# A change to a kernel

A Trainium2 kernel in raw Bass. Each change is traced through the code before it is run; then its result is given, and at the end why.

## The inputs

From the reference program:

~~~python
D_MODEL = 1024
BATCH = 1
SEQ = 256
DEPTH = 1
N_Q_HEADS = 8
N_KV_HEADS = 2
HEAD_DIM = 64
WINDOW = 128
ATTN_BLOCK = WINDOW
ROPE_THETA = 10000.0
MLSTM_HEADS = 4
MLSTM_HEAD_DIM = 128
MLSTM_CHUNK = 64
CONV_WIDTH = 4
D_FF = -(-8 * D_MODEL // (3 * 256)) * 256
NORM_EPS = 1e-6
ATTN_Q_WIDTH = N_Q_HEADS * HEAD_DIM
ATTN_KV_WIDTH = N_KV_HEADS * HEAD_DIM
MLSTM_WIDTH = MLSTM_HEADS * MLSTM_HEAD_DIM
IN_SPLIT_SIZES = (ATTN_Q_WIDTH, ATTN_KV_WIDTH, ATTN_KV_WIDTH,
                  MLSTM_WIDTH, MLSTM_WIDTH, MLSTM_WIDTH, MLSTM_WIDTH,
                  MLSTM_HEADS, MLSTM_HEADS, D_MODEL, D_MODEL)
IN_WIDTH = sum(IN_SPLIT_SIZES)
MIX_A = D_MODEL // 2
MIX_B = D_MODEL - MIX_A
CHUNK = 128
A_GROUPS = 4
A_GROUP_DIM = MIX_A // A_GROUPS
B_HEAD_DIM = 64
B_HEADS = MIX_B // B_HEAD_DIM
LORA_W = 64
LORA_A = 64
LORA_G = 160
RWKV_COLS = 3 * MIX_B + LORA_W + LORA_A + LORA_G
IN_COLS = 2 * MIX_A + RWKV_COLS
ALPHA = (2 * DEPTH) ** 0.25
BETA = (8 * DEPTH) ** -0.25
def setup_inputs(seed=0):
    out = dict(first_inputs(seed))
    for name, value in second_inputs(seed + 1).items():
        if name != "x":
            out[name + "_2"] = value
    return out
def setup_inputs(seed=0):
    import zlib
    import numpy as np
    out = dict(_drawn_inputs(seed))
    spreads = {}
    factors = {'conv_b': 8.0,
     'attn_sinks': 8.0,
     'mlstm_norm_w': 3.187,
     'g_post_ffn': 2.826,
     'emb_ln_b_2': 2.793,
     'b_ada_2': 4.908,
     'sg_ln_g_2': 29.749,
     'sg_ln_b_2': 64.0,
     'b_s_2': 6.971,
     'w_up_2': 8.0,
     'a0_2': 8.0,
     'a_up_2': 2.899,
     'k_k_2': 23.105,
     'k_a_2': 7.474,
     'r_k_2': 2.978,
     'lnx_g_2': 27.967,
     'lnx_b_2': 64.0,
     'ln1_b_2': 2.819,
     'ln2_b_2': 2.906}
    for name, (base, spread) in spreads.items():
        noise = np.random.default_rng([zlib.crc32(name.encode()), seed]).standard_normal(out[name].shape)
        drawn = base * np.exp(spread * noise) if base else spread * noise
        out[name] = __import__('jax').numpy.asarray(drawn.astype(out[name].dtype))
    for name, factor in factors.items():
        out[name] = (out[name] * factor).astype(out[name].dtype)
    return out
~~~

## The kernel

This version passes the check below. Parts that the changes do not touch are left out, as marked.

~~~python
import math
import numpy as np
import concourse.bass as bass
from concourse import mybir
from contextlib import ExitStack
S = 256
D = 1024
P = 128
MT = S // P
KT = D // P
FF = 2816
FT = FF // P
HQ, HG, DH = 8, 2, 64
HM, DM = 4, 128
L = 64
NCH = S // L
SLOT = 4 * 520
RAW = 3
HL = 2
NEG = -1e30
EPS = 1e-6
LN_EPS = 1e-5
GN_EPS = 64e-5
ALPHA = 2 ** 0.25
# ... lines 25 to 28 left out
ROUND = 12582912.0
SIN_MAX = 3.1415925
CONST = {}
# ... lines 32 to 37 left out
CONST_N = _at
# ... lines 39 to 42 left out
    def put(name, v):
        a, b = CONST[name]
        c[:, a:b] = v
# ... lines 46 to 74 left out
def first_rows(rows):
    at, out = 0, {}
    for name, n in rows:
        out[name] = (at, at + n)
        at += n
    return out, at
def stream():
    head = ["c0", "c1", "c2", "c3", "o_if", "qm", "km", "c4", "vm", "c5", "qa", "c6", "kva", "c7", "g0", "c8", "g1",
            "c9", "g2", "g3", "ba0", "ba1", "bm0", "bm1", "wo0", "wo1"]
    first = [x for j in range(FT // 2) for x in ([f"ff{j}"] + ([f"c{9 + j}"] if 1 <= j <= 10 else []))]
    middle = ["dn1", "pu", "pv", "r", "k", "v", "lora", "c20", "c21", "wo2", "wo3"]
    second = [x for j in range(FT // 2) for x in ([f"gf{j}"] + ([f"c{18 + j}"] if j in (4, 5) else []))]
    count = lambda n: {"b": 1, "d": 11}.get(n[0], 1 if n == "kva" else 2)
    return [(n, count(n)) for n in head + first + middle + second + ["dn2"]]
PIECES = [(0, 512 * i) for i in (0, 1, 2, 3, 6, 7, 8, 9, 4, 5, 10, 11)] + \
         [(1, 512 * i) for i in (0, 1, 2, 3, 6, 7, 8, 9, 4, 5, 10, 11)]
GATES = (8, 9, 10, 11, 20, 21, 22, 23)
ITEMS = stream()
def build(nc, A, out):
    fp = mybir.dt.float32
    ALU = mybir.AluOpType
    ACT = mybir.ActivationFunctionType
    AX = mybir.AxisListType.X
    ctx = ExitStack()
    with ctx:
        sems = {}
        def sem(name):
            if name not in sems:
                sems[name] = ctx.enter_context(nc.semaphore(name))
            return sems[name]
        def sb(name, shape):
            return ctx.enter_context(nc.sbuf_tensor(name, shape, fp))
        fr = mybir.dt.float32r
        ARENA = 20496
# ... lines 109 to 111 left out
        def rounded(name, at, shape):
            return nc.alloc_sbuf_tensor_at(name, [P] + shape, fr, offset=arena_at + 4 * at)
# ... lines 114 to 116 left out
        whi = ctx.enter_context(nc.sbuf_tensor("whi", [P, HL, SLOT], fr))
        wlo = ctx.enter_context(nc.sbuf_tensor("wlo", [P, HL, SLOT], fr))
# ... lines 119 to 135 left out
        posi = ctx.enter_context(nc.sbuf_tensor("posi", [P, MT], mybir.dt.int32))
        def C(name):
            a, b = CONST[name]
            return cst[:, a:b]
        ident = C("ident")
        def region(at, n):
            assert at + n <= ARENA, (at, n)
            return arena[:, at:at + n]
        pos = [0]
        def take(n):
            pos[0] += n
            return region(pos[0] - n, n)
# ... lines 148 to 211 left out
        bank = [ctx.enter_context(nc.psum_tensor(f"bank{i}", [P, 512], fp)) for i in range(8)]
        def wsrc(w, r0, nk, c0, n):
            return w[0, r0:r0 + nk * P, c0:c0 + n].rearrange("(k p) n -> p k n", p=P)
        def cut(buf, i, nk, n):
            return buf[:, i, 0:nk * n].rearrange("p (k n) -> p k n", k=nk)
        IN1 = {"o_if": (2304, 520), "qm": (768, 512), "km": (1280, 512), "vm": (1792, 512), "qa": (0, 512),
               "kva": (512, 256), "g0": (2824, 512), "g1": (3336, 512), "g2": (3848, 512), "g3": (4360, 512)}
        IN2 = {"pu": (0, 512), "pv": (512, 512), "r": (1024, 512), "k": (1536, 512), "v": (2048, 512),
               "lora": (2560, 288)}
        def sources(name):
            if name in IN1 or name in IN2:
                w, (c0, n) = (A["w_in"], IN1[name]) if name in IN1 else (A["w_in_2"], IN2[name])
                nk = 8 if name == "kva" else 4
                return [(nk, n, [(wsrc(w, P * k, nk, c0, n), 0, n)]) for k in range(0, 8, nk)]
            if name[0] == "c":
                i, c0 = PIECES[int(name[1:])]
                w = (A["w_ada"], A["w_ada_2"])[i][0, :, c0:c0 + 512].rearrange("(p k) n -> p k n", k=8)
                return [(4, 512, [(w[:, k:k + 4, :], 0, 512)]) for k in (0, 4)]
            if name[0] == "b":
                w = A["w_branch_attn"] if name[1] == "a" else A["w_branch_mlstm"]
                return [(4, 512, [(wsrc(w, 0, 4, 512 * int(name[2]), 512), 0, 512)])]
            if name[:2] == "wo":
                n = int(name[2])
                w = (A["w_out"], A["w_out_2"])[n // 2]
                return [(4, 512, [(wsrc(w, P * k, 4, 512 * (n % 2), 512), 0, 512)]) for k in (0, 4)]
            if name[:2] == "ff":
                c0 = 256 * int(name[2:])
                return [(4, 512, [(wsrc(A["w_ffn_gate"], P * k, 4, c0, 256), 0, 256),
                                  (wsrc(A["w_ffn_up"], P * k, 4, c0, 256), 256, 512)]) for k in (0, 4)]
            if name[:2] == "gf":
                c0 = 256 * int(name[2:])
                return [(4, 512, [(wsrc(A["w_ffn_in_2"], P * k, 4, c0, 256), 0, 256),
                                  (wsrc(A["w_ffn_in_2"], P * k, 4, FF + c0, 256), 256, 512)]) for k in (0, 4)]
            w = A["w_ffn_down"] if name == "dn1" else A["w_ffn_out_2"]
            return [(2, 1024, [(wsrc(w, P * k, 2, 0, 1024), 0, 1024)]) for k in range(0, FT, 2)]
        place, order, split_n, pairs = {}, [], 0, 0
        total = [0] * RAW
        for name, n in ITEMS:
            pair = None
            if name[0] != "d":
                pair = pairs
                pairs += 1
            blocks = sources(name)
            assert len(blocks) == n, name
            first = split_n
            for i, (nk, width, parts) in enumerate(blocks):
                b = len(order)
                total[b % RAW] += 16 * len(parts)
                split = None
                if name[0] != "c":
                    split = split_n
                    split_n += 1
                order.append((name, i, nk, width, parts, total[b % RAW], split))
            place[name] = (pair, first, split_n)
        at_block = {}
        for b, o in enumerate(order):
            at_block.setdefault(o[0], []).append(b)
        block = ctx.enter_context(nc.Block())
        @block.sync
        def _(sp):
            sp.dma_start(xt[:, :, :], A["x"][0].rearrange("(m p) n -> p m n", p=P)).then_inc(sem("x_in"), 16)
            for b, (_, _, nk, width, parts, _, _) in enumerate(order):
                if b >= RAW:
                    sp.wait_ge(sem("block_ready"), b - RAW + 1)
                for src, a, z in parts:
                    sp.dma_start(cut(raw, b % RAW, nk, width)[:, :, a:z], src).then_inc(sem(f"raw{b % RAW}_in"), 16)
            for m in range(MT):
                sp.wait_ge(sem("y_out"), m + 1)
                sp.dma_start(out[0, m * P:(m + 1) * P, :], xt[:, m, :]).then_inc(sem("out_stored"), 16)
            sp.wait_ge(sem("out_stored"), 16 * MT)
        @block.gpsimd
        def _(pool):
            pool.memset(conv_in[:, :, 0:3], 0.0).then_inc(sem("pads"), 1)
            pool.memset(vaug[:, :, :, 128:129], 1.0).then_inc(sem("pads"), 1)
            pool.memset(cstate[:, 0, :, :], 0.0).then_inc(sem("pads"), 1)
            pool.memset(resets[0:4, 0, :], 1.0).then_inc(sem("pads"), 1)
            pool.memset(resets[0:4, 1, :], 0.0).then_inc(sem("pads"), 1)
            pool.wait_ge(sem("pads"), 5)
            pool.memset(resets[0:4, 0, :].rearrange("p (c n) -> p c n", c=NCH)[:, :, 0:1], 0.0).then_inc(sem("pads"), 1)
            pool.memset(resets[0:4, 1, :].rearrange("p (c n) -> p c n", c=NCH)[:, :, 0:1], NEG).then_inc(sem("pads"), 1)
            def start_piece(a):
                i, c0 = PIECES[a]
                if a >= 2:
                    pool.wait_ge(sem("piece_done"), a - 1)
                pool.memset(acc[:, a % 2, :], 0.0).then_inc(sem("acc_zero"), 1)
                pool.wait_ge(sem("acc_zero"), a + 1)
                pool.dma_start(acc[0:1, a % 2, :], (A["b_ada"], A["b_ada_2"])[i][0:1, c0:c0 + 512])\
                    .then_inc(sem(f"acc{a % 2}_started"), 16)
            def spread(dst, src, s):
                pool.dma_start(dst, src.partition_broadcast(P)).then_inc(s, 16)
            for a in range(2):
                start_piece(a)
            spread(bsm[:, 0:8], A["b_if"][0], sem("spread1"))
            spread(bsm[:, 8:16], A["attn_sinks"][0], sem("spread1"))
            spread(bcs[:, 0, :], A["mlstm_norm_w"][0], sem("spread1"))
            spread(bcs[:, 1, :], A["sg_ln_g_2"][0], sem("spread1"))
            spread(bcs[:, 2, :], A["sg_ln_b_2"][0], sem("spread1"))
            spread(bc[:, 0, :], A["g_post_mix"][0], sem("spread1"))
            spread(bc[:, 1, :], A["g_post_ffn"][0], sem("spread1"))
            for a in range(2, 10):
                start_piece(a)
            pool.wait_ge(sem("h_ready"), 4)
            spread(bc[:, 2, :], A["emb_ln_g_2"], sem("spread2"))
            spread(bc[:, 3, :], A["emb_ln_b_2"], sem("spread2"))
            for a in range(10, 22):
                start_piece(a)
            pool.wait_ge(sem("emb_done"), 2)
            pool.dma_start(lup[0:64, :], A["w_up_2"][0]).then_inc(sem("lora_in"), 16)
            pool.dma_start(lup[64:128, :], A["a_up_2"][0]).then_inc(sem("lora_in"), 16)
            pool.dma_start(gu0, A["g_up_2"][0, 0:128, :]).then_inc(sem("lora_in"), 16)
            pool.dma_start(gu1[96:128, :], A["g_up_2"][0, 128:160, :]).then_inc(sem("lora_in"), 16)
            pool.dma_start(wsr, A["w_s_2"][0].rearrange("g t s -> t g s")).then_inc(sem("ws_in"), 16)
            pool.memset(praw[:, :, 0:1], 0.0).then_inc(sem("pads2"), 1)
            pool.wait_ge(sem("h_ready"), 6)
            pool.memset(ms, 0.0).then_inc(sem("pads2"), 1)
            pool.memset(reset, 1.0).then_inc(sem("pads2"), 1)
            pool.wait_ge(sem("pads2"), 3)
            pool.memset(reset.rearrange("p (q n) -> p q n", q=16)[:, :, 0:1], 0.0).then_inc(sem("pads2"), 1)
            for a in range(22, 24):
                start_piece(a)
            pool.wait_ge(sem("yb_ready"), 1)
            spread(bc[:, 0, :], A["ln1_g_2"][0], sem("spread3"))
            spread(bc[:, 1, :], A["ln1_b_2"][0], sem("spread3"))
            spread(bc[:, 2, :], A["ln2_g_2"][0], sem("spread3"))
            spread(bc[:, 3, :], A["ln2_b_2"][0], sem("spread3"))
        def flat(name):
            a = A[name]
            if name == "conv_w":
                return a[0].rearrange("j (t p) -> (j t) p", p=P)
            if name == "b_s_2":
                return a[0]
            if name == "r_k_2":
                return a[0].rearrange("(t h) n -> t (h n)", h=2)
            return a[0].rearrange("(t p) -> t p", p=P)
        @block.scalar
        def _(act):
            chain = [0]
            def step(ins):
                chain[0] += 1
                ins.then_inc(sem("act_chain"), 1)
                act.wait_ge(sem("act_chain"), chain[0])
            def item(name):
                pair, _, z = place[name]
                act.wait_ge(sem("blocks_done"), z)
                return bank[2 * (pair % 2)], bank[2 * (pair % 2) + 1]
            def freed(name, ins):
                ins.then_inc(sem(f"pair{place[name][0] % 2}_free"), 1)
            act.dma_start(cst[:, :], A["const"]).then_inc(sem("const_in"), 16)
            act.dma_start(cc[:, 0, :], A["c"][0].rearrange("(p k) -> p k", k=8)).then_inc(sem("c_in"), 16)
# ... lines 361 to 372 left out
            def split(name):
                for b in at_block[name]:
                    _, _, nk, width, _, count, g = order[b]
                    act.wait_ge(sem(f"raw{b % RAW}_in"), count)
                    if g >= HL:
                        act.wait_ge(sem("blocks_done"), g - HL + 1)
                    act.activation(whi[:, g % HL, 0:nk * width], raw[:, b % RAW, 0:nk * width], ACT.Copy)\
                       .then_inc(sem("hi_ready"), 1)
            def scale_h(u):
                g = gain[:, u, :]
                sh = modT[:, u // 2, (24 if u % 2 else 0):(32 if u % 2 else 8)]
                act.wait_ge(sem("gain_ready"), u + 1)
                for k in range(4):
                    act.wait_ge(sem("hx_turned"), 4 * u + k // 2 + 1)
                    act.activation(hx[:, k, :], bank[4 + k // 2][:, 256 * (k % 2):256 * (k % 2) + 256], ACT.Identity,
                                   bias=sh[:, k:k + 1], scale=g[:, k:k + 1]).then_inc(sem("hx_scaled"), 1)
            def branch_gates(n):
                for h, b in enumerate(item(f"g{n}")):
                    ins = act.activation(gT[:, 4 * n + 2 * h:4 * n + 2 * h + 2, :],
                                         b[:, :].rearrange("p (t n) -> p t n", t=2), ACT.Sigmoid)
                    ins.then_inc(sem("gT_ready"), 1) if h == 0 else freed(f"g{n}", ins)
            act.wait_ge(sem("x_in"), 16)
            for m in range(MT):
# ... lines 396 to 405 left out
            split("qm")
            b0, b1 = item("o_if")
            act.activation(osig[:, 0, :], b0[:, :], ACT.Sigmoid).then_inc(sem("osig_ready"), 1)
            freed("o_if", act.activation(osig[:, 1, :], b1[:, :], ACT.Sigmoid))
            split("km")
            for t0, name, nxt in ((0, "qm", "vm"), (4, "km", None)):
                for h, b in enumerate(item(name)):
                    act.wait_ge(sem("pads"), 1)
                    ins = act.activation(conv_in[:, t0 + 2 * h:t0 + 2 * h + 2, 3:259],
                                         b[:, :].rearrange("p (t n) -> p t n", t=2), ACT.Copy)
                    if h == 0:
                        ins.then_inc(sem("conv_raw"), 1)
                    else:
                        freed(name, ins)
                if nxt:
                    split(nxt)
# ... lines 422 to 429 left out
            for m, b in enumerate(item("vm")):
                ins = act.activation(vaug[:, m, :, 0:128], b[:, :].rearrange("p (h n) -> p h n", h=HM), ACT.Copy)
                ins.then_inc(sem("v_ready"), 1) if m == 0 else freed("vm", ins)
            split("qa")
            split("kva")
# ... lines 435 to 499 left out
            def std(n, a, z):
                act.wait_ge(sem("var_ready"), n)
                act.activation(st[:, a:z], st[:, a:z], ACT.Sqrt).then_inc(sem("std_ready"), 1)
# ... lines 503 to 531 left out
            feed_forward("ff", "dn1", 0)
            act.wait_ge(sem("blocks_done"), place["dn1"][2])
            for m in range(MT):
                for half in range(2):
# ... lines 536 to 542 left out
            for name, dst, nxt in (("pu", gu, "pv"), ("pv", gv, "r")):
                split(nxt)
                act.wait_ge(sem("h_ready"), 6)
                for m, b in enumerate(item(name)):
                    ins = act.activation(dst[:, m, :], b[:, :], ACT.Gelu_apprx_tanh)
                    ins.then_inc(sem("gelu_done"), 1) if m == 0 else freed(name, ins)
            act.wait_ge(sem("gvar_ready"), 1)
            act.activation(st[:, 132:134], st[:, 132:134], ACT.Sqrt).then_inc(sem("gstd_ready"), 1)
            act.wait_ge(sem("pads2"), 1)
            for t0, name, nxt in ((0, "r", "k"), (4, "k", "v"), (8, "v", "lora")):
                split(nxt)
                for h, b in enumerate(item(name)):
                    ins = act.activation(praw[:, t0 + 2 * h:t0 + 2 * h + 2, 1:257],
                                         b[:, :].rearrange("p (t n) -> p t n", t=2), ACT.Copy)
                    ins.then_inc(sem("praw_ready"), 1) if h == 0 else freed(name, ins)
            b0, b1 = item("lora")
            act.activation(praw[:, 12:14, 1:257], b0[:, :].rearrange("p (t n) -> p t n", t=2), ACT.Copy)\
               .then_inc(sem("praw_ready"), 1)
            freed("lora", act.activation(praw[:, 14, 1:257], b1[:, 0:256], ACT.Copy))
# ... lines 562 to 615 left out
        def _(dve):
            chain = [0]
            def step(ins):
                chain[0] += 1
                ins.then_inc(sem("dve_chain"), 1)
                dve.wait_ge(sem("dve_chain"), chain[0])
            def item(name):
                pair, _, z = place[name]
                dve.wait_ge(sem("blocks_done"), z)
                return bank[2 * (pair % 2)], bank[2 * (pair % 2) + 1]
            def freed(name, ins):
                ins.then_inc(sem(f"pair{place[name][0] % 2}_free"), 1)
            def bcast(ap, n):
                return ap.unsqueeze(len(ap.shape)).to_broadcast(list(ap.shape) + [n])
            TT = dve.tensor_tensor
            TS = dve.tensor_scalar
            STT = dve.scalar_tensor_tensor
# ... lines 633 to 635 left out
            def rms_rows(n):
                dve.wait_ge(sem("squares"), 2 * n + 2)
                step(TS(st[:, 2:4], st[:, 0:2], 1.0 / D, EPS, ALU.mult, ALU.add))
                step(dve.reciprocal(st[:, 2:4], st[:, 2:4]))
                dve.nop().then_inc(sem("var_ready"), 1)
# ... lines 641 to 655 left out
            step(TS(red[:, :, 1, :], ang[:, :, 1, :], 1 / (2 * math.pi), 0.25, ALU.mult, ALU.add))
            step(TS(red, red, ROUND, None, ALU.add))
            step(TS(red, red, ROUND, None, ALU.subtract))
            for piece in (TWO_PI_1, TWO_PI_2, TWO_PI_3):
                a2, r2 = (v.rearrange("p m f c -> p (m f c)") for v in (ang, red))
                step(STT(a2, r2, -piece, a2, ALU.mult, ALU.add))
            step(TS(ang[:, :, 1, :], ang[:, :, 1, :], math.pi / 2, None, ALU.add))
            TS(red, ang, SIN_MAX, -SIN_MAX, ALU.min, ALU.max).then_inc(sem("angles"), 1)
            def pair_wait(name):
                dve.wait_ge(sem(f"pair{place[name][0] % 2}_free"), place[name][0] // 2 + 1)
            def prepare(name):
                for b in at_block[name]:
                    _, i, nk, width, _, count, g = order[b]
                    if g is not None:
                        dve.wait_ge(sem("hi_ready"), g + 1)
                        TT(wlo[:, g % HL, 0:nk * width], raw[:, b % RAW, 0:nk * width],
                           whi[:, g % HL, 0:nk * width].bitcast(fp), ALU.subtract).then_inc(sem("block_ready"), 1)
                        continue
                    a = int(name[1:])
                    which = PIECES[a][0]
                    dve.wait_ge(sem(f"raw{b % RAW}_in"), count)
                    if i == 0:
                        dve.wait_ge(sem(f"acc{a % 2}_started"), 16 * (a // 2 + 1))
                        if a == 0:
                            dve.wait_ge(sem("c_in"), 32)
                        if a == 12:
                            dve.wait_ge(sem("cs_ready"), 1)
                    w = cut(raw, b % RAW, nk, width)
                    for k in range(4):
                        step(STT(acc[:, a % 2, :], w[:, k, :], cc[:, which, 4 * i + k:4 * i + k + 1],
                                 acc[:, a % 2, :], ALU.mult, ALU.add))
                    dve.nop().then_inc(sem("block_ready"), 1)
                    if i == 1:
                        dve.nop().then_inc(sem("acc_ready"), 1)
            def collect_piece(a, gpost=None):
                i, c0 = PIECES[a]
                dve.wait_ge(sem("piece_done"), a + 1)
                b0 = bank[2 * (place[f"c{a}"][0] % 2)]
                if a in GATES:
                    dst = gg[:, c0 % 1024:c0 % 1024 + 512]
                    ins = dve.tensor_copy(dst, b0[:, :]) if gpost is None else \
                        TT(dst, b0[:, :], gpost[:, c0 % 1024:c0 % 1024 + 512], ALU.mult)
                else:
                    ins = dve.tensor_copy(modT[:, i, c0 // P:c0 // P + 4], b0[:, 0:4])
                step(ins)
                dve.nop().then_inc(sem(f"pair{place[f'c{a}'][0] % 2}_free"), 1)
            def gains(u, g):
                i, c0 = u // 2, (32 if u % 2 else 8)
                sc = modT[:, i, c0:c0 + 8]
                step(TS(gain[:, u, :], sc, 1.0, None, ALU.add))
                if g is not None:
                    step(TT(gain[:, u, :], gain[:, u, :], g, ALU.mult))
                dve.nop().then_inc(sem("gain_ready"), 1)
            def scale_h(u):
                sh = modT[:, u // 2, (24 if u % 2 else 0):(32 if u % 2 else 8)]
                for k in range(4, 8):
                    dve.wait_ge(sem("hx_turned"), 4 * u + k // 2 + 1)
                    TS(hx[:, k, :], bank[4 + k // 2][:, 256 * (k % 2):256 * (k % 2) + 256], gain[:, u, k:k + 1],
                       sh[:, k:k + 1], ALU.mult, ALU.add).then_inc(sem("dve_chain"), 1)
                chain[0] += 4
                for n in range(2):
                    if n == 0:
                        dve.wait_ge(sem("hx_scaled"), 4 * u + 4)
                    else:
                        dve.wait_ge(sem("dve_chain"), chain[0])
                    t = slice(4 * n, 4 * n + 4)
                    step(dve.tensor_copy(hh[:, t, :], hx[:, t, :]))
                    TT(hl[:, t, :], hx[:, t, :], hh[:, t, :].bitcast(fp), ALU.subtract).then_inc(sem("h_ready"), 1)
            for a in range(4):
                prepare(f"c{a}")
                if a:
                    collect_piece(a - 1)
            collect_piece(3)
            gains(0, v1T[:, v1["g_pre_mix"][0]:v1["g_pre_mix"][1]])
            scale_h(0)
            prepare("o_if")
            prepare("qm")
            item("o_if")
            dve.wait_ge(sem("spread1"), 7 * 16)
            for m in range(MT):
                TT(st[:, 240 + 8 * m:248 + 8 * m], bank[4 + m][:, 0:8], bsm[:, 0:8], ALU.add)\
                    .then_inc(sem("if_ready"), 1)
            dve.wait_ge(sem("osig_ready"), 1)
            dve.wait_ge(sem(f"pair{place['o_if'][0] % 2}_free"), place["o_if"][0] // 2 + 1)
            for m in range(MT):
                step(TT(osig[:, m, :], osig[:, m, :], bcs[:, 0, :], ALU.mult))
            prepare("km")
            prepare("c4")
            for t in range(8):
# ... lines 745 to 751 left out
                else:
                    dve.wait_ge(sem(f"pair{place[name][0] % 2}_free"), place[name][0] // 2 + 1)
                w = lambda j: v1T[:, v1["conv_w"][0] + 8 * j + t:v1["conv_w"][0] + 8 * j + t + 1]
                cb = v1T[:, v1["conv_b"][0] + t:v1["conv_b"][0] + t + 1]
# ... lines 756 to 762 left out
            def row(i):
                return rows[0:4, i, :]
            def chunked(i):
                return rows[0:4, i, :].rearrange("p (c n) -> p c n", c=NCH)
# ... lines 767 to 790 left out
            def rotate(src, nh, m, dst):
                w = nh * 64
                v = src.rearrange("p (h f c) -> p h f c", h=nh, f=2)
                fa = rope_a[:, 0:w].rearrange("p (h f c) -> p h f c", h=nh, f=2)
                fb = rope_b[:, 0:w].rearrange("p (h f c) -> p h f c", h=nh, f=2)
                cos = cossin[:, m, 1, :].unsqueeze(1).to_broadcast([P, nh, 32])
                sin = cossin[:, m, 0, :].unsqueeze(1).to_broadcast([P, nh, 32])
                for f in range(2):
                    step(TT(fa[:, :, f, :], v[:, :, f, :], cos, ALU.mult))
                    step(TT(fb[:, :, f, :], v[:, :, f, :], sin, ALU.mult))
                step(TT(dst(0), fa[:, :, 0, :], fb[:, :, 1, :], ALU.subtract))
                return TT(dst(1), fa[:, :, 1, :], fb[:, :, 0, :], ALU.add)
            dve.wait_ge(sem("cossin_ready"), 1)
            for m, b in enumerate(item("qa")):
# ... lines 805 to 819 left out
                dve.nop().then_inc(sem("qr_ready"), 1)
            dve.nop().then_inc(sem(f"pair{place['qa'][0] % 2}_free"), 1)
            collect_piece(6)
            prepare("c7")
            for m, b in enumerate(item("kva")):
# ... lines 825 to 828 left out
                dve.nop().then_inc(sem("va_ready"), 1)
            dve.nop().then_inc(sem(f"pair{place['kva'][0] % 2}_free"), 1)
            prepare("g0")
            collect_piece(7)
# ... lines 833 to 857 left out
                dve.wait_ge(sem("ms_done"), h2 + 1)
# ... lines 859 to 863 left out
            for c in range(NCH - 1):
                for h2 in range(2):
                    dve.wait_ge(sem("kv_done"), 2 * c + h2 + 1)
                    for h in range(2 * h2, 2 * h2 + 2):
                        src = bank[4 + 2 * (c % 2) + h2][:, 129 * (h % 2):129 * (h % 2) + 129]
                        if c == 0:
                            ins = dve.tensor_copy(cstate[:, 1, h, :], src)
                        else:
                            ins = STT(cstate[:, c + 1, h, :], cstate[:, c, h, :],
                                      st[:, 96 + 4 * h + c:97 + 4 * h + c], src, ALU.mult, ALU.add)
                        step(ins)
                    dve.nop().then_inc(sem("state_ready"), 1)
            prepare("g3")
# ... lines 877 to 905 left out
            for m in range(MT):
                for h2 in range(2):
                    dve.wait_ge(sem("inter_done"), 2 * m + h2 + 1)
                    dve.wait_ge(sem("intra_ready"), 2 * m + h2 + 1)
                    for h in range(2 * h2, 2 * h2 + 2):
                        ins = STT(intra[:, m, h, :], bank[6 + h2][:, 129 * (h % 2):129 * (h % 2) + 129],
                                  st[:, 64 + 16 * m + 8 + h:64 + 16 * m + 9 + h], intra[:, m, h, :],
                                  ALU.mult, ALU.add)
                        if h % 2:
                            ins.then_inc(sem("inter_used"), 1)
                        else:
                            step(ins)
                dve.wait_ge(sem("inter_used"), 2 * m + 2)
                den = st[:, 136 + 4 * m:140 + 4 * m]
# ... lines 920 to 949 left out
            for n in range(4):
                dve.wait_ge(sem(f"pair{place[f'g{n}'][0] % 2}_free"), place[f"g{n}"][0] // 2 + 1)
            prepare("bm0")
            for n in range(2):
                if n:
                    prepare("bm1")
                for h, b in enumerate(item(f"ba{n}")):
                    t = 4 * n + 2 * h
                    step(TT(gT[:, t:t + 2, :], b[:, :].rearrange("p (t n) -> p t n", t=2), gT[:, t:t + 2, :],
                            ALU.mult))
                dve.nop().then_inc(sem(f"pair{place[f'ba{n}'][0] % 2}_free"), 1)
            for n in range(2):
                for h, b in enumerate(item(f"bm{n}")):
                    t = 4 * n + 2 * h
                    step(TT(gT[:, 8 + t:10 + t, :], b[:, :].rearrange("p (t n) -> p t n", t=2),
                            gT[:, 8 + t:10 + t, :], ALU.mult))
                dve.nop().then_inc(sem(f"pair{place[f'bm{n}'][0] % 2}_free"), 1)
                t = slice(4 * n, 4 * n + 4)
                step(TT(gT[:, t, :], gT[:, t, :], gT[:, 8 + 4 * n:12 + 4 * n, :], ALU.add))
# ... lines 969 to 972 left out
            def post_rms(n, banks, free, squares):
# ... lines 974 to 986 left out
                for name in free:
                    dve.nop().then_inc(sem(f"pair{place[name][0] % 2}_free"), 1)
            prepare("wo0")
            prepare("wo1")
# ... lines 991 to 999 left out
            def feed_forward(letter, down, n, pieces, gpost):
                names = [x for x, _ in ITEMS]
                for j in range(FT // 2):
# ... lines 1003 to 1014 left out
                    dve.nop().then_inc(sem("ffp_ready"), 1)
                    dve.nop().then_inc(sem(f"pair{place[name][0] % 2}_free"), 1)
                    dve.wait_ge(sem("ffh_ready"), q + 1)
                    t = slice(2 * j, 2 * j + 2)
# ... lines 1019 to 1030 left out
            feed_forward("ff", "dn1", 0, 10, bc[:, 1, :])
            dve.wait_ge(sem("blocks_done"), place["dn1"][2])
            post_rms(1, [(bank[4], bank[5]), (bank[6], bank[7])], (), 4)
            def layer_norm(n, g, b):
# ... lines 1035 to 1092 left out
            def shift(t0, t1, rows_):
                for t in range(t0, t1):
                    now = praw[0:rows_, t, 1:257]
                    d = dtmp[0:rows_, t % 4, :]
                    mu = v2T[0:rows_, v2["mu_shift_2"][0] + t:v2["mu_shift_2"][0] + t + 1]
                    step(TT(d, praw[0:rows_, t, 0:256], now, ALU.subtract))
                    step(STT(pm[0:rows_, t, :], d, mu, now, ALU.mult, ALU.add))
            def raw_in(name):
                pair_wait(name)
# ... lines 1102 to 1108 left out
            def col(name, j):
                c0 = v2[name][0] + j
                return v2T[:, c0:c0 + 1]
# ... lines 1112 to 1153 left out
            def quad(b, w):
                return b[:, :].rearrange("p (q w n) -> p q w n", w=w, n=L) if w > 1 else \
                    b[:, :].rearrange("p (q n) -> p q n", n=L)
            ar = C("ar").rearrange("p (w n) -> p w n", w=2)
            def masked(dst, src, mask_name, n):
                return TT(dst, src, C(mask_name).unsqueeze(1).to_broadcast([P, n, L]), ALU.mult)
# ... lines 1160 to 1175 left out
            def collect(n, dst, add):
                for h in range(2):
                    dve.wait_ge(sem("inv_done"), 2 * n + h + 1)
                    src = quad(bank[4 + 2 * (n % 2) + h], 1)
                    s = slice(8 * h, 8 * h + 8)
                    step(TT(dst[:, s, :], src, add[:, s, :], ALU.add) if add is not None
                         else dve.tensor_copy(dst[:, s, :], src))
                    dve.nop().then_inc(sem("inv_ready"), 1)
# ... lines 1184 to 1236 left out
            def post_ln(banks):
                for m in range(MT):
                    for h in range(2):
                        step(TT(xn[:, 1024 + 512 * h:1536 + 512 * h], banks[m][h][:, :],
                                gg[:, 512 * h:512 * h + 512], ALU.mult))
                    step(STT(xt[:, m, :], xt[:, m, :], ALPHA, xn[:, 1024:2048], ALU.mult, ALU.add))
            collect_piece(20)
            collect_piece(21)
            prepare("wo2")
            prepare("wo3")
            w0, w1 = item("wo2"), item("wo3")
            post_ln([(w0[0], w1[0]), (w0[1], w1[1])])
            for name in ("wo2", "wo3"):
                dve.nop().then_inc(sem(f"pair{place[name][0] % 2}_free"), 1)
            prepare("gf0")
            dve.wait_ge(sem("spread3"), 64)
            for m in layer_norm(6, bc[:, 0, :], bc[:, 1, :]):
                dve.nop().then_inc(sem("ln1_done"), 1)
            scale_h(3)
            feed_forward("gf", "dn2", 1, 22, None)
            dve.wait_ge(sem("blocks_done"), place["dn2"][2])
            post_ln([(bank[4], bank[5]), (bank[6], bank[7])])
            for m in layer_norm(7, bc[:, 2, :], bc[:, 3, :]):
                dve.nop().then_inc(sem("y_out"), 1)
        @block.tensor
        def _(pe):
            mm = nc.tensor.matmul
            tr = nc.tensor.transpose
            def start_item(name):
                pair, _, _ = place[name]
                if pair >= 2:
                    pe.wait_ge(sem(f"pair{pair % 2}_free"), pair // 2)
                return bank[2 * (pair % 2)], bank[2 * (pair % 2) + 1]
            def weights(g):
                b = [o[6] for o in order].index(g)
                _, i, nk, width, _, _, _ = order[b]
                pe.wait_ge(sem("block_ready"), b + 1)
                return i, nk, cut(whi, g % HL, nk, width), cut(wlo, g % HL, nk, width)
            def piece(a):
                b0, _ = start_item(f"c{a}")
                pe.wait_ge(sem("acc_ready"), a + 1)
                if a in GATES:
                    last = mm(b0[:, :], C("ones"), acc[:, a % 2, :], start=True, stop=True)
                else:
                    for t in range(4):
                        last = mm(b0[:, t:t + 1], acc[:, a % 2, t * P:(t + 1) * P], C("ones")[:, 0:1],
                                  start=True, stop=True)
                last.then_inc(sem("piece_done"), 1)
            def tokens_out(name, n, src, extra=None):
                banks = start_item(name)
                xh, xl = src
                _, g0, g1 = place[name]
                for g in range(g0, g1):
                    i, nk, wh, wl = weights(g)
                    for dsts, c0, cn in ([([bank[4][:, 0:8], bank[5][:, 0:8]], extra, 8)] if extra else []) + \
                            [([banks[0][:, 0:n], banks[1][:, 0:n]], 0, n)]:
                        for m in range(MT):
                            t = slice(m * P, (m + 1) * P)
                            for k in range(nk):
                                kk_ = nk * i + k
                                first, end = g == g0 and k == 0, g == g1 - 1 and k == nk - 1
                                c = slice(c0, c0 + cn)
                                mm(dsts[m], xh[:, kk_, t], wh[:, k, c], start=first, stop=False)
                                mm(dsts[m], xh[:, kk_, t], wl[:, k, c], start=False, stop=False)
                                last = mm(dsts[m], xl[:, kk_, t], wh[:, k, c], start=False, stop=end)
                    last.then_inc(sem("blocks_done"), 1)
            def features_out(name, cols, src):
                banks = start_item(name)
                xh, xl = src
                _, g0, g1 = place[name]
                for g in range(g0, g1):
                    i, nk, wh, wl = weights(g)
                    for t, c0 in enumerate(cols):
                        o = banks[t // 2][:, 256 * (t % 2):256 * (t % 2) + 256]
                        in_bank = [x for x in range(len(cols)) if x // 2 == t // 2]
                        for k in range(nk):
                            kk_ = nk * i + k
                            first = g == g0 and k == 0 and t == in_bank[0]
                            end = g == g1 - 1 and k == nk - 1 and t == in_bank[-1]
                            c = slice(c0, c0 + P)
                            mm(o, wh[:, k, c], xh[:, kk_, :], start=first, stop=False)
                            mm(o, wh[:, k, c], xl[:, kk_, :], start=False, stop=False)
                            last = mm(o, wl[:, k, c], xh[:, kk_, :], start=False, stop=end)
                    last.then_inc(sem("blocks_done"), 1)
            def turn_h(src):
                for k in range(8):
                    for m in range(MT):
                        last = tr(bank[4 + k // 2][:, 256 * (k % 2) + P * m:256 * (k % 2) + P * m + P],
                                  src(m)[:, k * P:(k + 1) * P], ident)
                    if k % 2:
                        last.then_inc(sem("hx_turned"), 1)
# ... lines 1328 to 1336 left out
            for a in range(4):
                piece(a)
            pe.wait_ge(sem("h_ready"), 2)
            tokens_out("o_if", 512, modulated, extra=512)
            features_out("qm", four, modulated)
            features_out("km", four, modulated)
            pe.wait_ge(sem("if_ready"), 2)
            for w in range(2):
                for m in range(MT):
                    last = tr(bank[7][0:4, 256 * w + P * m:256 * w + P * m + P],
                              st[:, 240 + 8 * m + 4 * w:244 + 8 * m + 4 * w], ident)
            last.then_inc(sem("if_turned"), 1)
            piece(4)
            tokens_out("vm", 512, modulated)
            piece(5)
            tokens_out("qa", 512, modulated)
            piece(6)
            tokens_out("kva", 256, modulated)
            piece(7)
            pe.wait_ge(sem("rows_exp"), 4)
            for m in range(MT):
                for q, r in enumerate((0, 4, 5, 6)):
                    tr(bank[7][:, 16 * m + 4 * q:16 * m + 4 * q + 4], rows[0:4, r, m * P:(m + 1) * P], ident[0:4, 0:4])
            for h in range(HM):
                last = mm(bank[7][:, 32 + 4 * h:36 + 4 * h], ident[0:4, h:h + 1].to_broadcast([4, P]), rows[0:4, 2, 16:20],
                          start=True, stop=True)
            last.then_inc(sem("cols_turned"), 1)
            for h2 in range(2):
                for h in range(2):
                    last = mm(bank[4 + h2][:, 256 * h:256 * h + 256], ident[0:4, 2 * h2 + h:2 * h2 + h + 1].to_broadcast([4, P]),
                              rows[0:4, 7, :], start=True, stop=True)
                last.then_inc(sem("bm_spread"), 1)
            features_out("g0", four, modulated)
            piece(8)
            pe.wait_ge(sem("k_scaled"), 1)
            pe.wait_ge(sem("arg_ready"), 1)
            for m in range(MT):
                for h in range(HM):
                    last = tr(bank[4 + m][:, h * P:(h + 1) * P], qk[:, 4 + h, m * P:(m + 1) * P], ident)
                last.then_inc(sem("kc_turned"), 1)
            for h2 in range(2):
                for h in range(2):
                    for m in range(MT):
                        t = slice(m * P, (m + 1) * P)
                        last = mm(bank[6 + h2][:, 256 * h + P * m:256 * h + P * m + P], qk[:, 4 + 2 * h2 + h, t],
                                  qk[:, 2 * h2 + h, t], start=True, stop=True)
                last.then_inc(sem("ms_done"), 1)
            features_out("g1", four, modulated)
            piece(9)
            pe.wait_ge(sem("kw_ready"), 2)
            pe.wait_ge(sem(f"pair{place['vm'][0] % 2}_free"), place["vm"][0] // 2 + 1)
            pe.wait_ge(sem("v_ready"), 1)
            pe.wait_ge(sem("pads"), 3)
            pe.wait_ge(sem("sw_ready"), 2)
            for c in range(NCH - 1):
                rows_ = slice(L * (c % 2), L * (c % 2) + L)
                for h2 in range(2):
                    if c == 2:
                        pe.wait_ge(sem("state_ready"), h2 + 1)
                    for h in range(2 * h2, 2 * h2 + 2):
                        last = mm(bank[4 + 2 * (c % 2) + h2][:, 129 * (h % 2):129 * (h % 2) + 129],
                                  kw[rows_, c // 2, h, :], vaug[rows_, c // 2, h, :], start=True, stop=True)
                    last.then_inc(sem("kv_done"), 1)
            features_out("g2", four, modulated)
            pe.wait_ge(sem("state_ready"), 6)
            for m in range(MT):
                pe.wait_ge(sem("qr_ready"), m + 1)
                for i in range(4):
                    last = tr(bank[4 + m][:, i * P:(i + 1) * P], qr[:, m, i * P:(i + 1) * P], ident)
                last.then_inc(sem("qr_turned"), 1)
            pe.wait_ge(sem("qr_ready"), 4)
            for m in range(MT):
                last = tr(bank[6][:, m * P:(m + 1) * P], kr[:, m, :], ident)
            last.then_inc(sem("qr_turned"), 1)
            pe.wait_ge(sem("qT_ready"), 3)
            def scores(m, h, b, at, n):
                g, i = h // 4, h % 4
                half = slice(64 * g, 64 * g + 64)
                return mm(b[:, at:at + n], qT[half, i, m * P:(m + 1) * P], kT[half, S - n if m else 0:S if m else n],
                          start=True, stop=True)
            for b in range(2):
                for h in range(4):
                    last = scores(0, 4 * b + h, bank[4 + b], 128 * h, 128)
                last.then_inc(sem("s_done"), 1)
            for b in range(4):
                if b >= 2:
                    pe.wait_ge(sem("s_masked"), b - 1)
                for h in range(2):
                    last = scores(1, 2 * b + h, bank[(6, 7, 4, 5)[b]], 256 * h, 256)
                last.then_inc(sem("s_done"), 1)
            features_out("g3", four, modulated)
            for n in range(6):
                m = 0 if n < 2 else 1
# ... lines 1430 to 1466 left out
                        pe.wait_ge(sem("inter_used"), h2 + 1)
                    for h in range(2 * h2, 2 * h2 + 2):
                        for half in range(2):
                            c = 2 * m + half
                            last = mm(bank[6 + h2][L * half:L * half + L, 129 * (h % 2):129 * (h % 2) + 129],
                                      qk[:, h, c * L:(c + 1) * L], cstate[:, c, h, :], start=True, stop=True)
                    last.then_inc(sem("inter_done"), 1)
            pe.wait_ge(sem("intra_ready"), 4)
            for m in range(MT):
                for i in range(4):
                    last = tr(bank[4 + m][:, i * P:(i + 1) * P], ya[:, m, i * P:(i + 1) * P], ident)
                last.then_inc(sem("ya_turned"), 1)
            pe.wait_ge(sem("inter_used"), 4)
            for m in range(MT):
                pe.wait_ge(sem("ym_ready"), m + 1)
                for i in range(4):
                    last = tr(bank[6 + m][:, i * P:(i + 1) * P], ym[:, m, i * P:(i + 1) * P], ident)
                last.then_inc(sem("ym_turned"), 1)
            pe.wait_ge(sem("ya_split"), 2)
            features_out("ba0", four, (yah, yal))
            features_out("ba1", four, (yah, yal))
            pe.wait_ge(sem("ym_split"), 2)
            features_out("bm0", four, (ymh, yml))
            features_out("bm1", four, (ymh, yml))
            pe.wait_ge(sem("merged_ready"), 2)
            tokens_out("wo0", 512, merged)
            tokens_out("wo1", 512, merged)
            pe.wait_ge(sem("xn_ready"), 4)
            turn_h(lambda m: xn[:, m * D:(m + 1) * D])
            def feed_forward(letter, down, n):
                names = [x for x, _ in ITEMS]
                pe.wait_ge(sem("h_ready"), 4 + 4 * n)
                for j in range(FT // 2):
                    name = f"{letter}{j}"
                    features_out(name, four, modulated)
                    if names[names.index(name) + 1][0] == "c":
                        piece(int(names[names.index(name) + 1][1:]))
                for g in range(*place[down][1:]):
                    i, nk, wh, wl = weights(g)
                    for k in range(nk):
                        t = nk * i + k
                        pe.wait_ge(sem("ff_ready"), n * (FT // 2) + t // 2 + 1)
                        for m in range(MT):
                            x = slice(m * P, (m + 1) * P)
                            for c in range(2):
                                o, cs = bank[4 + 2 * m + c][:, :], slice(512 * c, 512 * c + 512)
                                mm(o, ffh[:, t, x], wh[:, k, cs], start=(t == 0), stop=False)
                                mm(o, ffh[:, t, x], wl[:, k, cs], start=False, stop=False)
                                last = mm(o, ffl[:, t, x], wh[:, k, cs], start=False, stop=(t == FT - 1))
                    last.then_inc(sem("blocks_done"), 1)
            feed_forward("ff", "dn1", 0)
            pe.wait_ge(sem("emb_done"), 2)
            turn_h(lambda m: xt[:, m, :])
            pe.wait_ge(sem("h_ready"), 6)
            tokens_out("pu", 512, modulated)
            tokens_out("pv", 512, modulated)
            pe.wait_ge(sem("ws_in"), 16)
            for g in range(4):
                last = tr(bank[4][:, g * P:(g + 1) * P], wsr[:, g, :], ident)
            last.then_inc(sem("ws_turned"), 1)
            features_out("r", four, modulated)
            features_out("k", four, modulated)
            features_out("v", four, modulated)
            features_out("lora", [0, P, 288 - P], modulated)
            pe.wait_ge(sem("wsT_ready"), 1)
            for m in range(MT):
                pe.wait_ge(sem("gv_ready"), m + 1)
                for g in range(4):
                    last = mm(bank[4 + m][:, g * P:(g + 1) * P], wsT[:, g, :], gv[:, m, g * P:(g + 1) * P],
                              start=True, stop=True)
                last.then_inc(sem("sg_done"), 1)
            for m in range(MT):
                pe.wait_ge(sem("ga_ready"), m + 1)
                for i in range(4):
                    last = tr(bank[6 + m][:, i * P:(i + 1) * P], gu[:, m, i * P:(i + 1) * P], ident)
# ... lines 1542 to 1560 left out
            def head_sums(src, dst, s):
                for j in range(4):
                    last = mm(dst, heads[:, j, :], src[:, j, :], start=(j == 0), stop=(j == 3))
                last.then_inc(s, 1)
            def head_spread(s):
                for j in range(4):
                    for g in range(2):
                        last = mm(bank[4 + j // 2][L * g:L * g + L, 256 * (j % 2):256 * (j % 2) + 256],
                                  ident[0:8, 2 * j + g:2 * j + g + 1].to_broadcast([8, L]), nrm[0:8, :],
                                  start=True, stop=True)
                    if j % 2:
                        last.then_inc(s, 1)
# ... lines 1573 to 1586 left out
            def each(q0, q1):
                for q in range(q0, q1):
                    for g in range(2):
                        yield q, q // 4, q % 4, half[g]
# ... lines 1591 to 1617 left out
            def product(n, lhsT, rhs, ready):
                for h in range(2):
                    pe.wait_ge(sem("inv_ready"), ready + h)
                    for q, c, j, r in each(8 * h, 8 * h + 8):
                        last = mm(bank[4 + 2 * (n % 2) + h][r, L * (q % 8):L * (q % 8) + L], lhsT[r, q, :],
                                  rhs[r, q, :], start=True, stop=True)
                    last.then_inc(sem("inv_done"), 1)
# ... lines 1625 to 1681 left out
            head_spread(sem("ystd_spread"))
            piece(20)
            piece(21)
            pe.wait_ge(sem("yb_split"), 1)
            tokens_out("wo2", 512, cat)
# ... lines 1687 to 1690 left out
_INS = ["x", "c", "positions", "w_ada", "b_ada", "g_pre_mix", "g_post_mix", "w_in", "b_if", "conv_w", "conv_b",
# ... lines 1692 to 1696 left out
def kernel(**inputs):
# ... lines 1698 to 1704 left out
    for name in _INS + ["const"]:
        a = const if name == "const" else _np.ascontiguousarray(inputs[name])
        arrays[f"in_{name}"] = a
        args[name] = nc.dram_tensor(f"in_{name}", a.shape, _mybir.dt.from_np(a.dtype), kind="ExternalInput").ap()
    out = nc.dram_tensor("out_dram", (1, S, D), _mybir.dt.float32, kind="ExternalOutput").ap()
# ... lines 1710 to 1713 left out
~~~

## The check

Each version is built for the chip and then run in the instruction-level simulator with its race detector on. The run must end, and the outputs must be finite and agree with the reference within bounds. A version can fail by a data race, a semaphore race, a deadlock, NaN or inf, wrong values, a read of memory that it has not written, or a refusal by the build. The simulator fills memory that was never written with NaN and refuses most reads of bytes that still belong to an earlier tile. The race detector takes semaphore waits and drains, with what follows from them, as order. Queue order serves between TensorE's matmuls and transposes, except in the row-tile case below; on another engine it does not order a compute instruction's write after an earlier compute instruction's read, whatever the distance. It also counts as data races, when nothing orders them, two engines on one PSUM bank and 32-partition quadrant, reads included; two matmuls from different row tiles of one tiling mode into one bank and quadrant; and two Pool instructions in which different Q7 cores both read or both write the same 16 partitions, the cores being counted from each operand's start partition. A wait on an engine's compute instruction covers its earlier compute instructions. Most reads of SBUF or PSUM bytes last written under another tensor's name are refused, padding included.

## Change 1, to the kernel above

~~~diff
--- before.py
+++ after.py
@@ -248,7 +248,7 @@
         total = [0] * RAW
         for name, n in ITEMS:
             pair = None
-            if name[0] != "d":
+            if name[0] not in "cd":
                 pair = pairs
                 pairs += 1
             blocks = sources(name)
@@ -266,6 +266,14 @@
         at_block = {}
         for b, o in enumerate(order):
             at_block.setdefault(o[0], []).append(b)
+        def piece_place(a):
+            if a < 4:
+                return bank[a], 0
+            if a < 10:
+                return bank[6], a if a > 4 else 0
+            if a in (20, 21):
+                return bank[27 - a], 0
+            return bank[4 + a % 2], a - 1 if 12 <= a < 20 else 0
         block = ctx.enter_context(nc.Block())
         @block.sync
         def _(sp):
@@ -690,15 +698,15 @@
             def collect_piece(a, gpost=None):
                 i, c0 = PIECES[a]
                 dve.wait_ge(sem("piece_done"), a + 1)
-                b0 = bank[2 * (place[f"c{a}"][0] % 2)]
+                b0, _ = piece_place(a)
                 if a in GATES:
                     dst = gg[:, c0 % 1024:c0 % 1024 + 512]
                     ins = dve.tensor_copy(dst, b0[:, :]) if gpost is None else \
                         TT(dst, b0[:, :], gpost[:, c0 % 1024:c0 % 1024 + 512], ALU.mult)
                 else:
                     ins = dve.tensor_copy(modT[:, i, c0 // P:c0 // P + 4], b0[:, 0:4])
-                step(ins)
-                dve.nop().then_inc(sem(f"pair{place[f'c{a}'][0] % 2}_free"), 1)
+                ins.then_inc(sem("piece_used"), 1)
+                dve.wait_ge(sem("piece_used"), a + 1)
             def gains(u, g):
                 i, c0 = u // 2, (32 if u % 2 else 8)
                 sc = modT[:, i, c0:c0 + 8]
@@ -1273,7 +1281,9 @@
                 pe.wait_ge(sem("block_ready"), b + 1)
                 return i, nk, cut(whi, g % HL, nk, width), cut(wlo, g % HL, nk, width)
             def piece(a):
-                b0, _ = start_item(f"c{a}")
+                b0, used = piece_place(a)
+                if used:
+                    pe.wait_ge(sem("piece_used"), used)
                 pe.wait_ge(sem("acc_ready"), a + 1)
                 if a in GATES:
                     last = mm(b0[:, :], C("ones"), acc[:, a % 2, :], start=True, stop=True)
@@ -1382,13 +1392,15 @@
                                   qk[:, 2 * h2 + h, t], start=True, stop=True)
                 last.then_inc(sem("ms_done"), 1)
             features_out("g1", four, modulated)
-            piece(9)
             pe.wait_ge(sem("kw_ready"), 2)
             pe.wait_ge(sem(f"pair{place['vm'][0] % 2}_free"), place["vm"][0] // 2 + 1)
             pe.wait_ge(sem("v_ready"), 1)
             pe.wait_ge(sem("pads"), 3)
             pe.wait_ge(sem("sw_ready"), 2)
+            piece(9)
             for c in range(NCH - 1):
+                if c == 1:
+                    pe.wait_ge(sem("piece_used"), 10)
                 rows_ = slice(L * (c % 2), L * (c % 2) + L)
                 for h2 in range(2):
                     if c == 2:
@@ -1501,6 +1513,7 @@
                     features_out(name, four, modulated)
                     if names[names.index(name) + 1][0] == "c":
                         piece(int(names[names.index(name) + 1][1:]))
+                pe.wait_ge(sem("piece_used"), 20 + 4 * n)
                 for g in range(*place[down][1:]):
                     i, nk, wh, wl = weights(g)
                     for k in range(nk):
~~~

### Trace

1. The hunks.
- Hunk 1: `c` items get `pair = None`; every later item is renumbered, so its banks 0/1 or 2/3 and its `pair0_free`/`pair1_free` counts change.
- Hunk 2: `piece_place(a)` gives a bank and a `piece_used` count: a<4 bank a; 4..9 bank 6; 20 bank 7; 21 bank 6; others bank 4 + a%2.
- Hunk 3: `collect_piece` reads that bank, increments the new `piece_used` and waits for a+1; the `pair_free` increment and one `dve_chain` step go.
- Hunk 4: `piece` drops `start_item` and waits `piece_used >= used` when used is non-zero.
- Hunk 5: `piece(9)` moves below the `sw_ready` wait; `c == 1` waits `piece_used >= 10`.
- Hunk 6: the down projection waits `piece_used >= 20 + 4n`.

2. Pair numbering. New pairs: o_if 0, qm 1, km 2, vm 3, qa 4, kva 5, g0..g3 6..9. Each item still frees its parity once, and `start_item` waits pair//2. km waits `pair0_free >= 1`, given by ACT's `freed("o_if", ...)`. vm waits `pair1_free >= 1`, given for qm. qa waits `pair0_free >= 2`: km's free on ACT precedes `split("qa")`, so no cycle forms. Increments of one parity stay chained, since item p+2 starts only after p is freed.

3. Pieces 0..3, banks 0..3, no waits. o_if (banks 0, 1) and qm (banks 2, 3) have pair < 2 and skip `start_item`'s wait. Can they overwrite an uncollected piece? `pe.wait_ge(sem("h_ready"), 2)` precedes both; DVE raises `h_ready` in `scale_h(0)`, after `collect_piece(3)` and its wait `piece_used >= 4`. Closed.

4. `piece_used` counting. `dve.wait_ge(piece_used, a + 1)` needs collects in ascending order. One engine increments and waits after each one, so values map to single instructions. Printed order: 0..3, 6, 7, 20, 21; the other calls are left out. Each old collect had to come before the next same-parity item, which fits ascending order.

5. Pieces 4..7 in bank 6. `piece(4)` has used 0. The earlier user of bank 6 is `turn_h` (k = 4, 5), read by DVE in `scale_h(0)` before `h_ready` 2. `piece(5)` waits 5, meaning collect 4 is complete; `piece(6)` waits 6, `piece(7)` waits 7. Printed users in this stretch are banks 4, 5 (o_if extra) and bank 7 (`if_turned`, `cols_turned`), none in bank 6. DVE runs `collect_piece(6)`, then `prepare("c7")`, so `piece(7)` can start.

6. Piece 8. It waits 8, so collect 7 is complete, and writes all of `bank[6][:, :]` (8 is in GATES). PE's next writes to bank 6 are the `ms` matmuls, `bank[6 + h2][:, 256*h + P*m ...]` with h2 = 0. Between them stand only `k_scaled >= 1` and `arg_ready >= 1`, and no `piece_used >= 9`. Does `collect_piece(8)`, which reads bank 6 in full, complete before those writes? Only if DVE issues it before the increment of `arg_ready` or `k_scaled`.

7. The placement of that collect. After `prepare("g0")` and `collect_piece(7)` come lines 833 to 857, then `dve.wait_ge(ms_done, h2 + 1)`. `collect_piece(8)`, `arg_ready` and `k_scaled` are not printed, so their order is unseen. What the printed lines fix: c8's blocks follow g0's and precede g1's in `order`, and `block_ready` counts in block order, so `prepare("c8")` follows `prepare("g0")`. `piece(8)` follows `features_out("g0")` and `acc_ready` 9. `arg_ready`, waited for before banks 4/5 are overwritten by `kc_turned`, would follow the `bm_spread` matmuls, which PE issues before `features_out("g0")`. So the work behind `arg_ready` becomes possible before piece 8 exists, and nothing printed forces it after the collect.

8. What the old code required. Old pairs: c8 15, g1 16, c9 17. Collect 8 was needed only by `piece(9)` through `pair1_free >= 8`, after `features_out("g1")`, well after the `ms` matmuls. Printed collects run late: `collect_piece(6)` sits after the qa rotation, `collect_piece(7)` after `prepare("g0")`. The same lag puts collect 8 after `prepare("g1")`. The diff moves no DVE call. With the collect after `arg_ready`, DVE's read of bank 6 is ordered only after `piece_done` 9, and PE's `ms` write is unordered against it. The Trainium skill, PSUM — Partial Sum Buffer, states that two engines on one bank and quadrant collide whatever the columns. With the collect after the `ms_done` wait, the access is ordered but `gg` receives scores: wrong values. On printed lines PE has no wait that closes this. A wait `arg_ready >= 1` of count one could still close it if raised after the collect; this is the open point.

9. Piece 9. It waits `piece_used >= 9`, and now follows `sw_ready >= 2`, which releases banks 6/7 from the `ms` readers. That the move was needed for piece 9 shows bank 6 is shared with `ms`; the matching guard before `ms` is missing in print. In the kv loop c = 0 writes banks 4, 5; c = 1 writes banks 6, 7 after `piece_used >= 10`; c = 2 returns to 4, 5 under `state_ready`. Deadlock? DVE must run collect 9 before waiting `kv_done` 3. Old g3 needed c9's free, and `prepare("g2")` lies before the state loop; collect 9 is unseen, either there or after `prepare("g3")`. In the latter place DVE waits `kv_done` 3 while PE waits `piece_used` 10: a hang. The added wait suggests the earlier place, but no printed line proves it.

10. Pieces 10..19 in the first feed-forward. Piece 10 uses bank 4, 11 bank 5, both unguarded by `piece_used`; earlier readers are ACT's `scale_h(1)`, covered by `hx_scaled` and `h_ready >= 4`. Piece 12 (bank 4) waits 11, collect 10 done; piece 19 (bank 5) waits 18, collect 17 done. dn1 writes banks 4..7 after `piece_used >= 20`, so collects 18 and 19 are complete. DVE must collect 19 before its wait for dn1; `feed_forward` is partly left out.

11. Pieces 20, 21: banks 7 and 6, no wait. `head_spread` writes banks 4, 5, so it is clear of them. Earlier readers of banks 6/7 lie in left-out lines. Later, `turn_h` for `scale_h(3)` follows `ln1_done`, after both collects. Pieces 22, 23 use banks 4, 5 after `h_ready >= 8`; dn2 waits 24. Sound on printed lines.

12. Operands and space. No SBUF change; shapes of matmul outputs are unchanged, one bank each. The increment rides on the engine instruction itself.

13. Weighing. Pairs, pieces 0..7, 10..19 and 22, 23 close on quoted lines. The earliest open place is piece 8: PE rewrites bank 6 with the `ms` matmuls with no `piece_used >= 9`, while DVE's full-bank read follows only `piece_done`. Next come the possible hang at `piece_used >= 10` and the unguarded banks 6/7 for pieces 20, 21. A pass needs unseen waits to cover each of these. The forecast is a data race on PSUM bank 6.

Verdict before the run: it fails with a data race (chance of passing: 42 in 100).

### Result

The version failed with a data race.

~~~text
PsumBankConflict: PSUM bank conflict (core 0): DVE READ(bank6) and the earlier PE WRITE(bank6) both use PSUM bank 6, partitions 0-31, and nothing orders them: the earlier instruction is PE instruction #611 and engine DVE is only synchronized with PE instructions through #599.
Prior Instruction I-4194 :  PE Matmult out=[dt.float32@bank6_set+384:[[512, 128], [1, 128]]] in=[dt.float32@arena_set+3736:[[20496, 128], [1, 128]], dt.float32@arena_set+4760:[[20496, 128], [1, 128]]] start_tensor_calc=True stop_tensor_calc=True tile_size=(128, 128) tile_position=(0, 0)  update:S[ms_done]++1
Current Instruction I-1835 : DVE TensorTensor wait:S[piece_done]>=9 out=[dt.float32@gg_set:[[1024, 128], [1, 512]]] in=[dt.float32@bank6_set:[[512, 128], [1, 512]], dt.float32@bc_set:[[4096, 128], [1, 512]]] op=AluOpType.mult  update:S[piece_used]++1
~~~

## Trying a fix

Step 6 found it. PE #599 is piece 8, ending at `piece_done` 9; eight transposes and four matmuls later, #611 raises `ms_done`. The collect precedes DVE's `ms_done` wait, so `piece_used >= 9` before the `bank[6 + h2]` matmuls orders it without a cycle.

~~~diff
--- before.py
+++ after.py
@@ -1385,4 +1385,5 @@
                     last = tr(bank[4 + m][:, h * P:(h + 1) * P], qk[:, 4 + h, m * P:(m + 1) * P], ident)
                 last.then_inc(sem("kc_turned"), 1)
+            pe.wait_ge(sem("piece_used"), 9)
             for h2 in range(2):
                 for h in range(2):
~~~

The ninth `piece_used` increment rides on the DVE read of bank 6, so the matmuls behind `ms_done` can no longer overlap it. DVE reaches that read knowing PE only through #599, before the new wait, so the wait should be met. The remaining risk is hidden faults: collect 9 may lie behind `kv_done` 3, collect 19 behind the dn1 wait, or unseen readers of banks 6 and 7 may meet pieces 20 and 21. A pass is somewhat likelier than not. Chance of passing: 70 in 100.

The patched version passed the check.

The run confirms that the wait orders the bank 6 read before the `ms` matmuls and closes no cycle; the patched version was not run on a chip. It cures the fault. PE gives up running these matmuls beside the collect, which this bank sharing requires; the change itself is kept. The forecast's fears about collects 9 and 19 and pieces 20 and 21 rested on left-out lines; the check reported none.

## Why change 1 failed

Two engines may not use one PSUM bank and quadrant unless something orders them. The message states this rule, and the Trainium skill, PSUM — Partial Sum Buffer, agrees.

Before the change, piece 8 had pair 15 and so used bank 2, which `pair1_free` guarded. The `ms` lines were the same.

A chip would be harmed too (not run). By that page, overlapping access raises `PSUM_COLLISION` and a colliding read mostly returns wrong data. If PE finished first, `gg` would be computed from the `ms` products instead of the gate.

The trace in hindsight. Step 6 decided it: the missing `piece_used >= 9` was the fault. Step 1 is false in one part. Every later item is renumbered, but not every item changes banks: `o_if` (pair 4 to 0), `qm` (5 to 1), `km` (6 to 2), `qa` (10 to 4), `g0` (14 to 6), `g2` (18 to 8) and `g3` (19 to 9) keep their parity and so their banks. This did not affect the verdict.

Steps 7 and 8 could not see where the unprinted `collect_piece(8)` sits. The message settles their open point: `arg_ready` and `k_scaled` do not order the read, and the collect does not follow the `ms_done` wait either.

Steps 4, 9, 10 and 11 also rested on left-out lines. The patched version keeps `piece_used >= 10` and adds no `piece_used` wait before pieces 20 and 21 in banks 7 and 6. The simulator reported neither the feared hang nor a race there.

To carry over. When a result moves from a bank with its own free semaphore into a bank that other matmuls share, find the next PE write to that bank. Check that it is ordered, directly or through other waits, after the completion of the instruction that reads the result out.
